# A change to a kernel

A Trainium2 kernel in Tile. Each change is traced through the code before it is run; then its result is given, and at the end why.

## The inputs

From the reference program:

~~~python
D_MODEL = 2048
BATCH = 1
SEQ = 256
DEPTH = 2
CHUNK = 64
EPS = 1e-6
D_POOL = D_MODEL // 2
POOL_WINDOWS = (2, 4, 8, 16)
N_POOL_GROUPS = len(POOL_WINDOWS)
POOL_GROUP = D_POOL // N_POOL_GROUPS
D_CONV = D_MODEL // 2
CONV_K = 31
D_AB_IN = D_POOL + 2 * D_CONV
D_SHORT = D_MODEL
SHORT_K = 3
D_FF = 4 * D_MODEL
N_EVEN = (DEPTH + 1) // 2
N_ODD = DEPTH // 2
DEPTH_2 = 1
N_ATT_HEADS = 8
HEAD_DIM = 128
ATT_WIDTH = N_ATT_HEADS * HEAD_DIM
MOBA_BLOCK = 256
MOBA_TOPK = 3
Q_CHUNK = 128
N_SGU_GROUPS = 8
SGU_GROUP_DIM = 128
SGU_WIDTH = N_SGU_GROUPS * SGU_GROUP_DIM
SGU_CHUNK = 128
IN_SPLITS = (ATT_WIDTH, ATT_WIDTH, ATT_WIDTH, ATT_WIDTH,
             SGU_WIDTH, SGU_WIDTH, SGU_WIDTH,
             D_MODEL, D_MODEL)
IN_WIDTH = 4 * ATT_WIDTH + 3 * SGU_WIDTH + 2 * D_MODEL
NEG_INF = -1e30
_drawn_inputs = setup_inputs
def setup_inputs(seed=0):
    out = dict(first_inputs(seed))
    for name, value in second_inputs(seed + 1).items():
        if name != "x":
            out[name + "_2"] = value
    return out
def setup_inputs(seed=0):
    import zlib
    import numpy as np
    out = dict(_drawn_inputs(seed))
    spreads = {}
    factors = {'ffn_pre_g': 2.84,
     'ffn_post_g': 3.299,
     'conv_ln_g': 4.443,
     'conv_ln_b': 5.141,
     'norm_g_2': 8.0,
     'q_norm_g_2': 30.011,
     'k_norm_g_2': 30.722,
     'sgu_norm_g_2': 27.69,
     'b_spatial_2': 5.959}
    for name, (base, spread) in spreads.items():
        noise = np.random.default_rng([zlib.crc32(name.encode()), seed]).standard_normal(out[name].shape)
        drawn = base * np.exp(spread * noise) if base else spread * noise
        out[name] = __import__('jax').numpy.asarray(drawn.astype(out[name].dtype))
    for name, factor in factors.items():
        out[name] = (out[name] * factor).astype(out[name].dtype)
    return out
~~~

## The kernel

This version passes the check below. Parts that the changes do not touch are left out, as marked.

~~~python
from collections import deque
import numpy as np
import concourse.bacc as bacc
import concourse.bass as bass
import concourse.tile as tile
from concourse import mybir
from concourse.bass_utils import run_bass_kernel_spmd
F32 = mybir.dt.float32
F32R = mybir.dt.float32r
AF = mybir.ActivationFunctionType
ALU = mybir.AluOpType
AX = mybir.AxisListType
P = 128
S = 256
D = 2048
KT = D // P
HALF = 1024
EPS = 1e-6
TAPS = 31
NB = 6
NRAW = 4
NTMP = 10
WINDOWS = (2, 4, 8, 16)
NEG = -1e30
def stream():
    out = []
    def fm(arr, units, grouped=False):
        if grouped:
            out.extend(("g4", arr, tuple(units[:4]), i) for i in range(8))
            units = units[4:]
        for u in units:
            out.extend(("fm", arr, u, h) for h in range(2))
    def ffn(l):
        def f1(c):
            fm(f"w1_{l}", [c * 8 + i for i in range(8)], grouped=(c == 0))
        def f2(c):
            out.extend(("w2", f"w2_{l}", c, d) for d in range(16))
        f1(0)
        for c in range(1, 8):
            f1(c)
            f2(c - 1)
        f2(7)
    fm("ab_in", [8 + b * 8 + j for j in range(7) for b in range(2)], grouped=True)
    out.extend(("raw", "ab_u", blk, i) for blk in range(2) for i in range(8))
    fm("ab_in", [15, 23])
    out.extend(("pool", "pool", 0, h) for h in range(2))
    for h in range(2):
        out.extend(("fm", "ab_out", d, h) for d in range(16))
    ffn(0)
    fm("sc_in", [b * 16 + j for j in range(16) for b in (1, 2, 0)], grouped=True)
    fm("sc_out", list(range(16)), grouped=True)
    ffn(1)
# ... lines 53 to 62 left out
VEC = {}
def _vec(name, n):
    VEC[name] = (sum(v[1] for v in VEC.values()), n)
# ... lines 66 to 69 left out
NV = sum(v[1] for v in VEC.values())
class Body:
    def __init__(self, tc, aps):
# ... lines 73 to 78 left out
        self.hooks, self.bg = deque(), deque()
        self.hold = False
        self.rate = 1
    def dma(self, upto):
        live = [j for j in self.halves if j >= self.cur and self.seq[j][0] == "raw"]
        while self.loaded < min(upto, self.n, min(live + [self.n]) + NRAW):
            t = self.rawp.tile([P, HALF], F32, name="raw", tag="raw")
            self.nc.sync.dma_start(t, self.a["w"][self.loaded])
            self.raws[self.loaded] = t
            self.loaded += 1
    def prep(self, upto):
        while self.prepped < min(upto, self.n):
            j = self.prepped
            self.dma(j + 1)
            if j not in self.raws:
                break
            raw = self.raws.pop(j)
            self.prepped += 1
            if self.seq[j][0] == "raw":
                self.halves[j] = raw
                self.dma(self.prepped + NRAW)
                continue
            h = self.hp.tile([P, HALF], F32R, name="wh", tag="wh")
            l = self.hp.tile([P, HALF], F32R, name="wl", tag="wl")
            self.nc.scalar.activation(h, raw, AF.Copy)
            self.nc.vector.tensor_tensor(l, raw, h.bitcast(F32), ALU.subtract)
            self.halves[j] = (h, l)
            if self.cur:
                self.dma(self.prepped + NRAW)
    def flush(self):
        todo, self.pending = self.pending, []
        for f in todo:
            rest = f()
            if callable(rest):
                self.waiting.append(rest)
        if not self.hold:
            todo, self.waiting = self.waiting, []
            for f in todo:
                f()
    def run_late(self):
        todo, self.late = self.late, []
        for f in todo:
            f()
    def take(self, key, n=1):
        for i in range(n):
            assert self.seq[self.cur + i][0] == key[0] and self.seq[self.cur + i][1] == key[1], (
                key, self.seq[self.cur + i])
        if self.hooks:
            self.hooks.popleft()()
        self.flush()
        self.prep(self.cur + NB)
        self.run_late()
        budget = n * self.rate
        while self.bg and budget > 0:
            budget -= self.bg.popleft()() or 0
        got = [self.halves.pop(self.cur + i) for i in range(n)]
        self.cur += n
        return got
    def mm(self, ps, wt, i, xs, k, first, last, wide=True):
        h, l = wt[0][:, i * P:(i + 1) * P], wt[1][:, i * P:(i + 1) * P]
        te = self.nc.tensor
        if wide:
            te.matmul(ps[:, 0:512], h, xs[:, k, 0:512], start=first, stop=False)
            te.matmul(ps[:, 256:512], l, xs[:, k, 0:256], start=False, stop=last)
        else:
            te.matmul(ps[:, 0:256], h, xs[:, k, 0:256], start=first, stop=False)
            te.matmul(ps[:, 0:256], h, xs[:, k, 256:512], start=False, stop=False)
            te.matmul(ps[:, 0:256], l, xs[:, k, 0:256], start=False, stop=last)
    def bank(self, name="ps"):
        return self.psp.tile([P, 512], F32, name=name, tag="ps")
    def unit(self, key, xs, evac, wide=True, nh=2, k0=0):
        got = self.take(key, nh)
        ps = self.bank()
        n = nh * 8
        for k in range(n):
            self.mm(ps, got[k // 8], k % 8, xs, k0 + k, k == 0, k == n - 1, wide)
        self.pending.append(lambda: evac(ps))
    def group(self, key, fill, evacs, wide=True, first=False):
        xs = self.xs
        if first:
            for k in range(0, KT, 2):
                self.nc.sync.dma_start(self.x[:, k:k + 2], self.a["x"][:, k:k + 2])
                fill(k)
                fill(k + 1)
                if k < 12:
                    self.prep(k // 2 + 1)
        ps = [self.bank() for _ in range(4)]
        for i in range(8):
            h, l = self.take(("g4", key[1]))[0]
            for e in range(2):
                k = 2 * i + e
                if not first:
                    fill(k)
                for u in range(4):
                    o = (e * 4 + u) * P
                    self.mm(ps[u], (h[:, o:o + P], l[:, o:o + P]), 0, xs, k, k == 0, k == KT - 1, wide)
        for u in range(4):
            self.pending.append(lambda u=u: evacs[u](ps[u]))
    def as_group(self, key, evac, fill=None):
        xs = self.xs
        ps = [self.bank() for _ in range(2)]
        te = self.nc.tensor
        for i in range(8):
# ... lines 182 to 195 left out
        ps = [self.bank() for _ in range(2)]
# ... lines 197 to 204 left out
    def tmp(self, name="tmp", w=S):
        return self.tp.tile([P, w], F32, name=name, tag="tmp")
    def small(self, n, name="sm"):
        return self.sp.tile([P, n], F32, name=name, tag=f"sm{n}", bufs={1: 2, 2: 14, 8: 16, 16: 6}[n])
    def v(self, name, i, n=1):
        o = VEC[name][0]
        return self.vec[:, o + i:o + i + n]
    def add_halves(self, out, ps):
        t = self.tmp("half")
        self.nc.scalar.activation(t, ps[:, 0:256], AF.Copy)
        self.nc.vector.tensor_tensor(out, ps[:, 256:512], t, ALU.add)
    def split(self, hi, lo, src):
        self.nc.scalar.activation(hi, src, AF.Copy)
        self.late.append(lambda: self.nc.vector.tensor_tensor(lo, src, hi.bitcast(F32), ALU.subtract))
    def stat(self, acc, src, k):
        if k == 0:
            self.nc.scalar.activation(acc, src, AF.Square)
        else:
            q = self.tmp("sq")
            self.nc.scalar.activation(q, src, AF.Square)
            self.nc.vector.tensor_tensor(acc, acc, q, ALU.add)
    def token_sums(self, tiles):
        ps = self.bank("ssq")
        n = len(tiles)
        for i, t in enumerate(tiles):
            for b in range(2):
                self.nc.tensor.matmul(ps[:, b:b + 1], t[:, b * P:(b + 1) * P], self.cst["ones"][:, 0:1],
                                      start=i == 0 and b == 0, stop=i == n - 1 and b == 1)
        return ps[:, 0:2]
    def rsqrt(self, ssq, n, w, name="rs", pool_tile=None):
        ve = self.nc.vector
        a, y, t = self.small(w), self.small(w), self.small(w)
        out = pool_tile if pool_tile is not None else self.small(w, name)
        ve.tensor_scalar(a, ssq, 1.0 / n, EPS, ALU.mult, ALU.add)
        self.nc.scalar.activation(t, a, AF.Sqrt)
        ve.reciprocal(y, t)
        u = self.small(w)
        ve.tensor_tensor(u, y, y, ALU.mult)
        w2 = self.small(w)
        ve.scalar_tensor_tensor(w2, u, -0.5, a, ALU.mult, ALU.mult)
        ve.scalar_tensor_tensor(out, w2, 1.5, y, ALU.add, ALU.mult)
        return out
    def bcast(self, col):
        dg = self.tmp("diag")
        for b in range(2):
            self.nc.vector.tensor_scalar(dg[:, b * P:(b + 1) * P], self.cst["ident"], col[:, b:b + 1], None, ALU.mult)
        ps = self.bank("bc")
        self.nc.tensor.matmul(ps[:, 0:256], self.cst["ones"], dg, start=True, stop=True)
        return ps[:, 0:256]
    def warm(self, func):
        d = self.small(1, "warm")
        self.nc.scalar.activation(d, self.cst["ones"][:, 0:1], func)
    def fill_plain(self, g):
        def fill(k):
            hi, lo = self.xs[:, k, 0:256], self.xs[:, k, 256:512]
            self.nc.scalar.activation(hi, self.x[:, k], AF.Copy, scale=g[:, k:k + 1])
            self.nc.vector.scalar_tensor_tensor(lo, self.x[:, k], g[:, k:k + 1], hi.bitcast(F32),
                                                ALU.mult, ALU.subtract)
        return fill
    def fill_post(self, rps, g):
        m, plain = self.m, self.fill_plain(g)
        def fill(k):
            t = self.tmp("upd")
            self.nc.vector.tensor_tensor(t, m[:, k], rps, ALU.mult)
            self.nc.vector.tensor_tensor(self.x[:, k], self.x[:, k], t, ALU.add)
            plain(k)
        return fill
    def prenorm_hooks(self, gap=1):
        acc = self.accp.tile([P, S], F32, name="acc", tag="acc")
        self.hold = True
        def h0():
            for k in range(KT):
                self.stat(acc, self.x[:, k], k)
        def h1():
            ssq = self.token_sums([acc])
            self.rsqrt(ssq, D, 2, pool_tile=self.rcol)
        def h2():
            ps = self.bcast(self.rcol)
            self.nc.scalar.activation(self.rbc, ps, AF.Copy)
            self.hold = False
        nop = [lambda: None] * gap
        self.hooks.extend([h0] + nop + [h1] + nop + [h2])
    def post_rms(self, tiles, fold=None):
        ssq = self.token_sums(tiles)
        ve = self.nc.vector
        if fold is None:
            return self.rsqrt(ssq, D, 2)
        f2 = self.small(2)
        ve.tensor_tensor(f2, fold, fold, ALU.mult)
        s2 = self.small(2)
        ve.tensor_tensor(s2, ssq, f2, ALU.mult)
        y = self.rsqrt(s2, D, 2)
        out = self.small(2)
        ve.tensor_tensor(out, y, fold, ALU.mult)
        return out
    def m_stat(self, d, g):
        m, gain = self.m, lambda: self.nc.scalar.activation(m[:, d], m[:, d], AF.Copy, scale=g[:, d:d + 1])
        if d == 0:
            self.acc = self.accp.tile([P, S], F32, name="acc", tag="acc")
            self.nc.scalar.activation(self.acc, m[:, d], AF.Square)
            gain()
            return
        q = self.tmp("sq")
        self.nc.scalar.activation(q, m[:, d], AF.Square)
        gain()
        if d == KT - 1:
            self.sq_last = q
            return
        self.late.append(lambda: self.nc.vector.tensor_tensor(self.acc, self.acc, q, ALU.add))
        if d == KT - 3:
            self.warm(AF.Sqrt)
    def end_phase(self, fold=None):
        self.flush()
        self.run_late()
        return self.bcast(self.post_rms([self.acc, self.sq_last], fold))
    def mixer0(self):
        nc, tc, xs, m = self.nc, self.tc, self.xs, self.m
        ve, sc, te = nc.vector, nc.scalar, nc.tensor
        with tc.tile_pool(name="l0", bufs=1) as p, tc.tile_pool(name="l0r", bufs=3) as pr:
            ut = p.tile([P, 2, 1024], F32, name="ut")
            win = p.tile([P, 4, 384], F32, name="win")
            nc.scalar.dma_start(win, self.a["win"])
            cv = p.tile([P, 8, S], F32, name="cv")
            xp = p.tile([P, 8, 512], F32R, name="xp")
            st = {}
            def ev_u(c):
                def f(ps):
                    for b in range(2):
                        sc.activation(ut[:, b, c * 512:(c + 1) * 512], ps[b], AF.Copy, scale=self.rcol[:, b:b + 1])
                return f
# ... lines 335 to 341 left out
            def ev_v(j):
                def f(ps):
                    t = pr.tile([P, TAPS - 1 + S], F32, name="vt", tag="vt", bufs=8)
                    st["v", j] = t
                    ve.memset(t[:, 0:TAPS - 1], 0.0)
                    ve.tensor_tensor(t[:, TAPS - 1:], ps[:, 0:256], self.rbc, ALU.mult)
                return f
            def ev_g(j):
                def f(ps):
                    t = st["v", j]
                    s, sg = self.tmp("gs"), self.tmp("sig")
                    ve.tensor_tensor(s, ps[:, 0:256], self.rbc, ALU.mult)
                    sc.activation(sg, s, AF.Sigmoid)
                    self.late.append(lambda: ve.tensor_tensor(t[:, TAPS - 1:], t[:, TAPS - 1:], sg, ALU.mult))
                    self.bg.append(lambda: tap0(j, t))
                    self.bg.extend([lambda k=k: tap(j, t, k) for k in range(1, TAPS)])
                    self.bg.append(lambda: total(j))
                    if j == 7:
                        self.bg.extend(norm)
                return f
            def tap0(j, t):
                ve.tensor_scalar(cv[:, j], t[:, 0:S], self.v("conv_w", j * TAPS), self.v("conv_b", j),
                                 ALU.mult, ALU.add)
                return 1
            def tap(j, t, k):
                ve.scalar_tensor_tensor(cv[:, j], t[:, k:k + S], self.v("conv_w", j * TAPS + k), cv[:, j],
                                        ALU.mult, ALU.add)
                return 1
            def total(j):
                if j == 0:
                    st["ln"] = self.lnp.tile([P, 512], F32, name="ln")
                te.matmul(st["ln"][:, 0:256], self.cst["ones"], cv[:, j], start=j == 0, stop=j == 7)
            def center(j):
                ve.scalar_tensor_tensor(cv[:, j], st["ln"][:, 0:256], -1.0 / 1024, cv[:, j], ALU.mult, ALU.add)
                q = st["q", j] = self.tmp("sq")
                sc.activation(q, cv[:, j], AF.Square)
                return 1
            def var(j):
                te.matmul(st["ln"][:, 256:512], self.cst["ones"], st["q", j], start=j == 0, stop=j == 7)
            def ln_rs():
                row = self.sp.tile([1, S], F32, name="row", tag="row")
                sc.activation(row, st["ln"][0:1, 256:512], AF.Copy)
                ps = self.bank("lnv")
                for b in range(2):
                    te.matmul(ps[:, b:b + 1], row[:, b * P:(b + 1) * P], self.cst["ones"][0:1, 0:1],
                              start=b == 0, stop=b == 1)
                st["rs"] = self.rsqrt(ps[:, 0:2], 1024, 2)
                return 4
            def ln_bc():
                st["rb"] = self.accp.tile([P, S], F32, name="lnr", tag="lnr")
                sc.activation(st["rb"], self.bcast(st["rs"]), AF.Copy)
                self.warm(AF.Silu)
                return 2
            def act(j):
                t, y = self.tmp("ln"), self.tmp("ys")
                ve.tensor_tensor(t, cv[:, j], st["rb"], ALU.mult)
                sc.activation(y, t, AF.Silu, bias=self.v("ln_b", j), scale=self.v("ln_g", j))
                self.split(xs[:, 8 + j, 0:256], xs[:, 8 + j, 256:512], y)
                return 2
            norm = [lambda: center(0)]
            for i in range(1, 8):
                norm += [lambda i=i: center(i), lambda i=i: var(i - 1)]
            norm += [lambda: var(7), ln_rs, ln_bc] + [lambda j=j: act(j) for j in range(8)]
            g = self.v("mix_pre", 0, 16)
            acc = self.accp.tile([P, S], F32, name="acc", tag="acc")
            plain = self.fill_plain(g)
            def fill(k):
                plain(k)
                self.stat(acc, self.x[:, k], k)
            key = ("fm", "ab_in")
            self.hold = True
            self.group(key, fill, [ev_v(0), ev_g(0), ev_v(1), ev_g(1)], wide=False, first=True)
            self.rsqrt(self.token_sums([acc]), D, 2, pool_tile=self.rcol)
            sc.activation(self.rbc, self.bcast(self.rcol), AF.Copy)
            self.hold = False
            self.rate = 3
            for j in range(2, 7):
                self.unit(key, xs, ev_v(j), wide=False)
                self.unit(key, xs, ev_g(j), wide=False)
            for k in range(KT):
                sc.activation(m[:, k], self.x[:, k], AF.Copy, scale=g[:, k:k + 1])
            self.rate = 10
            for c in range(2):
                self.raw_group(("raw", "ab_u"), m, ev_u(c))
            self.rate = 3
            self.unit(key, xs, ev_v(7), wide=False)
            self.unit(key, xs, ev_g(7), wide=False)
            for j in range(8):
                pool(j)
            got = self.take(("pool", "pool"), 2)
            def ev_pool(i, ps):
                t = self.tmp("mix")
# ... lines 434 to 447 left out
                def f(ps):
                    ve.tensor_tensor(m[:, d], m[:, d], ps[:, 0:256], ALU.add)
                    self.m_stat(d, self.v("mix_post", 0, 16))
# ... lines 451 to 463 left out
    def ffn(self, l, rps):
        nc, m = self.nc, self.m
        ve, sc = nc.vector, nc.scalar
        with self.tc.tile_pool(name=f"ffn{l}", bufs=2) as p:
            hid = {}
            def ev1(c, i):
                def f(ps):
                    if i == 0:
                        hid[c] = p.tile([P, 8, 512], F32R, name="hid", tag="hid")
                    s = p.tile([P, S], F32, name="s", tag="s", bufs=10)
                    self.add_halves(s, ps)
                    def rest():
                        a, q = self.tmp("relu"), self.tmp("a2")
                        ve.scalar_tensor_tensor(a, s, 0.0, self.rbc, ALU.max, ALU.mult)
                        sc.activation(q, a, AF.Square)
                        self.split(hid[c][:, i, 0:256], hid[c][:, i, 256:512], q)
                    return rest
                return f
            def f1(c, first=0):
                for i in range(first, 8):
                    self.unit(("fm", f"w1_{l}"), self.xs, ev1(c, i))
            def ev2(c, d):
                def f(ps):
                    if c == 0:
                        sc.activation(m[:, d], ps[:, 0:256], AF.Copy)
                    else:
                        ve.tensor_tensor(m[:, d], m[:, d], ps[:, 0:256], ALU.add)
                    ve.tensor_tensor(m[:, d], m[:, d], ps[:, 256:512], ALU.add)
                    if c == 7:
                        self.m_stat(d, self.v("ffn_post", 16 * l, 16))
                return f
            def f2(c):
                for d in range(16):
                    self.unit(("w2", f"w2_{l}"), hid[c], ev2(c, d), nh=1)
            fill = self.fill_post(rps, self.v("ffn_pre", 16 * l, 16))
            self.group(("fm", f"w1_{l}"), fill, [ev1(0, i) for i in range(4)])
            self.prenorm_hooks()
            f1(0, 4)
# ... lines 502 to 506 left out
    def mixer1(self, rps):
        nc, m, xs = self.nc, self.m, self.xs
        ve, sc = nc.vector, nc.scalar
        with self.tc.tile_pool(name="sc", bufs=4) as p:
            st = {}
            r2 = p.tile([P, S], F32, name="r2", bufs=1)
            def ev_c(j):
                def f(ps):
                    st["c", j] = p.tile([P, S], F32, name="c", tag="c")
                    self.add_halves(st["c", j], ps)
                return f
            def ev_u(j):
                def f(ps):
                    s = p.tile([P, S], F32, name="u", tag="u")
                    self.add_halves(s, ps)
                    ve.tensor_tensor(s, s, st["c", j], ALU.mult)
                    def rest():
                        if j == 0:
                            ve.tensor_tensor(r2, self.rbc, self.rbc, ALU.mult)
                        t = p.tile([P, 2 + S], F32, name="cu", tag="cu")
                        ve.memset(t[:, 0:2], 0.0)
                        ve.tensor_tensor(t[:, 2:], s, r2, ALU.mult)
                        o = st["o", j] = p.tile([P, S], F32, name="co", tag="co")
                        ve.tensor_scalar(o, t[:, 0:S], self.v("sc_w", 3 * j), None, ALU.mult)
                        for k in (1, 2):
                            ve.scalar_tensor_tensor(o, t[:, k:k + S], self.v("sc_w", 3 * j + k), o,
                                                    ALU.mult, ALU.add)
                    return rest
                return f
            def ev_b(j):
                def f(ps):
                    s = p.tile([P, S], F32, name="b", tag="b")
                    self.add_halves(s, ps)
                    return lambda: ve.tensor_tensor(m[:, j], s, st["o", j], ALU.mult)
# ... lines 541 to 545 left out
            self.prenorm_hooks()
            for e in evs[4:]:
                self.unit(key, xs, e)
            def ev_o(d):
                def f(ps):
                    self.add_halves(m[:, d], ps)
                    self.m_stat(d, self.v("mix_post", 16, 16))
                return f
            self.flush()
            self.run_late()
            key = ("fm", "sc_out")
            self.group(key, self.fill_split(m), [ev_o(d) for d in range(4)])
            for d in range(4, 16):
                self.unit(key, xs, ev_o(d))
            return self.end_phase(fold=self.rcol)
    def hybrid(self, rps):
        nc, tc, m, xs, cst = self.nc, self.tc, self.m, self.xs, self.cst
        ve, sc, te = nc.vector, nc.scalar, nc.tensor
        att, su = m[:, 0:8], m[:, 8:16]
        ss8 = lambda: self.small(8)
        scale = 128.0 ** -0.5
        st = {}
        pb = tc.tile_pool(name="b2", bufs=1)
        p0 = pb.__enter__()
        vb = p0.tile([P, 2, 1024], F32, name="vb")
        with tc.tile_pool(name="att", bufs=2) as p:
            qk = {w: p.tile([P, 8, S], F32, name=w, bufs=1) for w in "qk"}
            v = p.tile([P, 2, 1024], F32, name="v", bufs=1)
            def ev_qk(w, c):
                def f(ps):
                    t = [p.tile([P, 512], F32, name="tok", tag="tok", bufs=4) for _ in range(2)]
# ... lines 577 to 579 left out
                    for b in range(2):
                        q = p.tile([P, 512], F32, name="tsq", tag="tsq", bufs=1)
                        sc.activation(q, t[b], AF.Square)
                        ve.tensor_reduce(ss[:, 4 * b:4 * b + 4], q.rearrange("p (h d) -> p h d", h=4),
                                         AX.X, ALU.add)
                    def norm():
                        r8 = self.rcol[:, :, None].to_broadcast([P, 2, 4])
                        halves = lambda a: a.rearrange("p (b h) -> p b h", b=2)
# ... lines 588 to 607 left out
                def f(ps):
                    for b in range(2):
                        sc.activation(dst[:, b, c * 512:(c + 1) * 512], ps[b], AF.Copy,
                                      scale=self.rcol[:, b:b + 1])
                return f
            def scores(h):
# ... lines 614 to 616 left out
                t = p.tile([P, 384], F32, name="lg", tag="lg")
# ... lines 618 to 631 left out
            def turn_p(h):
# ... lines 633 to 635 left out
                t = st["pt", h] = p.tile([P, 384], F32, name="pt", tag="pt")
# ... lines 637 to 666 left out
        pxa = tc.tile_pool(name="xab", bufs=1)
        px = pxa.__enter__()
        xa = px.tile([P, 8, 512], F32R, name="xa")
        xb = px.tile([P, 8, 512], F32R, name="xb")
        with tc.tile_pool(name="sgu", bufs=1) as p:
            wt = p.tile([P, 8, P], F32, name="wt")
            bs = p.tile([P, 8, P], F32, name="bs")
# ... lines 674 to 677 left out
            ss = p.tile([P, 16], F32, name="ss")
# ... lines 679 to 681 left out
            def ssq_v(b, c):
                q = p.tile([P, 512], F32, name="q", tag="q")
# ... lines 684 to 692 left out
                ve.scalar_tensor_tensor(sl, sl, st["rs"][:, 8 * b + g:8 * b + g + 1], cst["gs"], ALU.mult, ALU.mult)
# ... lines 694 to 709 left out
            def ev_ub(j):
                def f(ps):
                    s = self.tmp("ub")
                    self.add_halves(s, ps)
                    ve.tensor_tensor(s, s, self.rbc, ALU.mult)
                    sc.activation(su[:, j], s, AF.Gelu_apprx_tanh)
                return f
            def ev_z(src, dst, j):
                def f(ps):
                    s, z = self.tmp("z"), self.tmp("sz")
                    self.add_halves(s, ps)
                    ve.tensor_tensor(s, s, self.rbc, ALU.mult)
                    sc.activation(z, s, AF.Silu)
                    def g():
                        ve.tensor_tensor(z, z, src[:, j], ALU.mult)
                        sc.activation(dst[:, j, 0:256], z, AF.Copy)
                        ve.tensor_tensor(dst[:, j, 256:512], z, dst[:, j, 0:256].bitcast(F32), ALU.subtract)
                    self.late.append(g)
# ... lines 728 to 741 left out
        with tc.tile_pool(name="gate", bufs=2) as p:
            def ev_gate(w):
                def f(ps):
                    s = self.tmp("g")
                    self.add_halves(s, ps)
                    ve.tensor_tensor(s, s, self.rbc, ALU.mult)
                    z = st["gate", w] = p.tile([P, S], F32, name="gate" + w, tag="gate" + w)
                    sc.activation(z, s, AF.Sigmoid)
                return f
            def ev_proj(w, d):
                def f(ps):
                    s = self.tmp("y")
                    self.add_halves(s, ps)
                    if w == "a":
                        ve.tensor_tensor(m[:, d], s, st["gate", w], ALU.mult)
                    else:
                        ve.tensor_tensor(s, s, st["gate", w], ALU.mult)
                        ve.tensor_tensor(m[:, d], m[:, d], s, ALU.add)
# ... lines 760 to 765 left out
            def ev_out(d):
                def f(ps):
                    t = p.tile([P, S], F32, name="res", tag="res", bufs=4)
                    ve.tensor_tensor(t, self.x[:, d], ps[:, 0:256], ALU.add)
                    ve.tensor_tensor(t, t, ps[:, 256:512], ALU.add)
                    nc.sync.dma_start(self.a["out"][:, d], t)
# ... lines 772 to 781 left out
    def drain(self):
        while self.bg:
            self.bg.popleft()()
        self.run_late()
    def fill_split(self, src):
        def fill(k):
            hi, lo = self.xs[:, k, 0:256], self.xs[:, k, 256:512]
            self.nc.scalar.activation(hi, src[:, k], AF.Copy)
            self.nc.vector.tensor_tensor(lo, src[:, k], hi.bitcast(F32), ALU.subtract)
        return fill
    def build(self):
        nc, tc, a = self.nc, self.tc, self.a
        with tc.tile_pool(name="base", bufs=1) as base, \
                tc.tile_pool(name="raw", bufs=NRAW) as self.rawp, \
                tc.tile_pool(name="wts", bufs=NB) as self.hp, \
                tc.tile_pool(name="tmp", bufs=NTMP) as self.tp, \
                tc.tile_pool(name="small", bufs=4) as self.sp, \
                tc.tile_pool(name="acc", bufs=2) as self.accp, \
                tc.tile_pool(name="ps", bufs=7, space=bass.MemoryType.PSUM) as self.psp, \
                tc.tile_pool(name="ln", bufs=1, space=bass.MemoryType.PSUM) as self.lnp:
            self.x = base.tile([P, KT, S], F32, name="x")
            self.m = base.tile([P, KT, S], F32, name="m")
            self.xs = base.tile([P, KT, 512], F32R, name="xs")
            self.vec = base.tile([P, NV], F32, name="vec")
            self.rbc = base.tile([P, S], F32, name="rbc")
            self.rcol = base.tile([P, 2], F32, name="rcol")
            cst = base.tile([P, NC], F32, name="cst")
            self.cst = {}
            o = 0
            for name, w in CST:
                self.cst[name] = cst[:, o:o + w]
                o += w
            nc.scalar.dma_start(self.vec, a["vec"])
            nc.scalar.dma_start(cst[:, 0:NSHAPE], a["cst"])
            for i, w in enumerate("qks"):
                nc.scalar.dma_start(self.cst["g" + w], a["rows"][i].partition_broadcast(P))
            rps = self.mixer0()
            rps = self.ffn(0, rps)
            rps = self.mixer1(rps)
            rps = self.ffn(1, rps)
            self.hybrid(rps)
CST = (("ident", P), ("ones", P), ("mask", 2 * P), ("gq", P), ("gk", P), ("gs", P))
NC = sum(w for _, w in CST)
NSHAPE = NC - 3 * P
# ... lines 826 to 838 left out
def columns(a):
    return np.asarray(a).reshape(-1, P).T
def weight_stream(i):
    def fm(w):
        kt, n = w.shape[0] // P, w.shape[1] // P
        return w.reshape(kt // 8, 8, P, n, P).transpose(3, 0, 2, 1, 4)
    in2 = i["w_in_2"][0]
    pw = i["pool_w"][0].reshape(2, 2, 2, P, 2, P)
    src = {"ab_in": fm(i["ab_w_in"][0]), "ab_out": fm(i["ab_w_out"][0]),
           "pool": pw.transpose(0, 3, 1, 4, 2, 5)[None],
           "sc_in": fm(i["sc_w_in"][0]), "sc_out": fm(i["sc_w_out"][0]),
           "in2": fm(in2), "pa": fm(i["w_proj_a_2"][0]), "pb": fm(i["w_proj_b_2"][0]),
           "out2": fm(i["w_out_2"][0])}
    by_row = {n: w.reshape(8, 2, P, -1, 512).transpose(3, 0, 2, 1, 4)
              for n, w in (("in2", in2), ("ab_u", i["ab_w_in"][0]))}
# ... lines 854 to 858 left out
    for j, (kind, name, a, b) in enumerate(seq):
        if kind == "g4":
            for q, u in enumerate(a):
                out[j].reshape(P, 2, 4, P)[:, :, q] = src[name][u, b // 4, :, 2 * (b % 4):2 * (b % 4) + 2]
            continue
        part = (by_row[name] if kind in ("as", "raw") else src[name])[a, b]
        out[j].reshape(part.shape)[...] = part
    return out
def arrays(i):
    x = i["x"][0].reshape(S, KT, P).transpose(2, 1, 0)
    cols = {"mix_pre": columns(i["mix_pre_g"]), "mix_post": columns(i["mix_post_g"]),
            "ffn_pre": columns(i["ffn_pre_g"]), "ffn_post": columns(i["ffn_post_g"]),
# ... lines 871 to 880 left out
def kernel(**inputs):
    ins = arrays({n: np.asarray(v) for n, v in inputs.items()})
    nc = bacc.Bacc("TRN2", target_bir_lowering=False, num_devices=1)
    aps = {n: nc.dram_tensor(f"{n}_dram", list(v.shape), mybir.dt.from_np(v.dtype), kind="ExternalInput").ap()
           for n, v in ins.items()}
    aps["out"] = nc.dram_tensor("out_dram", [P, KT, S], F32, kind="ExternalOutput").ap()
# ... lines 887 to 889 left out
    got = r.results[0]["out_dram"]
    return np.ascontiguousarray(got.transpose(2, 1, 0)).reshape(1, S, D)
~~~

## The check

Each version is built for the chip and then run in the instruction-level simulator with its race detector on. The run must end, and the outputs must be finite and agree with the reference within bounds. A version can fail by a data race, a semaphore race, a deadlock, NaN or inf, wrong values, a read of memory that it has not written, or a refusal by the build. The simulator fills memory that was never written with NaN and refuses most reads of bytes that still belong to an earlier tile. Tile gives a tile its slot at its first write; tiles of one tag take their slots in the order in which the code first writes them, while other ready work may be reordered; a deadlock over slots is found when the kernel is built.

## Change 1, to the kernel above

~~~diff
--- before.py
+++ after.py
@@ -19,6 +19,8 @@
 TAPS = 31
 NB = 6
 NRAW = 4
+VG_FIRST = 12
+VG_RAW = 3
 NTMP = 10
 WINDOWS = (2, 4, 8, 16)
 NEG = -1e30
@@ -40,9 +42,11 @@
             f1(c)
             f2(c - 1)
         f2(7)
-    fm("ab_in", [8 + b * 8 + j for j in range(7) for b in range(2)], grouped=True)
+    vg = [8 + b * 8 + j for j in range(8) for b in range(2)]
+    fm("ab_in", vg[:VG_FIRST], grouped=True)
     out.extend(("raw", "ab_u", blk, i) for blk in range(2) for i in range(8))
-    fm("ab_in", [15, 23])
+    fm("ab_in", vg[VG_FIRST:16 - VG_RAW])
+    out.extend(("raw", "ab_in", u, h) for u in vg[16 - VG_RAW:] for h in range(2))
     out.extend(("pool", "pool", 0, h) for h in range(2))
     for h in range(2):
         out.extend(("fm", "ab_out", d, h) for d in range(16))
@@ -83,7 +87,9 @@
         live = [j for j in self.halves if j >= self.cur and self.seq[j][0] == "raw"]
         while self.loaded < min(upto, self.n, min(live + [self.n]) + NRAW):
             t = self.rawp.tile([P, HALF], F32, name="raw", tag="raw")
-            self.nc.sync.dma_start(t, self.a["w"][self.loaded])
+            for o in range(0, HALF, HALF if self.loaded else HALF // 2):
+                sl = slice(o, o + (HALF if self.loaded else HALF // 2))
+                self.nc.sync.dma_start(t[:, sl], self.a["w"][self.loaded][:, sl])
             self.raws[self.loaded] = t
             self.loaded += 1
     def prep(self, upto):
@@ -100,8 +106,10 @@
                 continue
             h = self.hp.tile([P, HALF], F32R, name="wh", tag="wh")
             l = self.hp.tile([P, HALF], F32R, name="wl", tag="wl")
-            self.nc.scalar.activation(h, raw, AF.Copy)
-            self.nc.vector.tensor_tensor(l, raw, h.bitcast(F32), ALU.subtract)
+            for o in range(0, HALF, HALF if j else HALF // 2):
+                sl = slice(o, o + (HALF if j else HALF // 2))
+                self.nc.scalar.activation(h[:, sl], raw[:, sl], AF.Copy)
+                self.nc.vector.tensor_tensor(l[:, sl], raw[:, sl], h[:, sl].bitcast(F32), ALU.subtract)
             self.halves[j] = (h, l)
             if self.cur:
                 self.dma(self.prepped + NRAW)
@@ -151,17 +159,25 @@
         ps = self.bank()
         n = nh * 8
         for k in range(n):
-            self.mm(ps, got[k // 8], k % 8, xs, k0 + k, k == 0, k == n - 1, wide)
+            if key[0] == "raw":
+                self.nc.tensor.matmul(ps[:, 0:256], got[k // 8][:, k % 8 * P:(k % 8 + 1) * P], xs[:, k0 + k],
+                                      start=k == 0, stop=k == n - 1)
+            else:
+                self.mm(ps, got[k // 8], k % 8, xs, k0 + k, k == 0, k == n - 1, wide)
         self.pending.append(lambda: evac(ps))
-    def group(self, key, fill, evacs, wide=True, first=False):
+    def group(self, key, fill, evacs, wide=True, first=None):
         xs = self.xs
         if first:
             for k in range(0, KT, 2):
                 self.nc.sync.dma_start(self.x[:, k:k + 2], self.a["x"][:, k:k + 2])
                 fill(k)
                 fill(k + 1)
-                if k < 12:
+                if k < 2 * NB:
                     self.prep(k // 2 + 1)
+                if k == 6:
+                    self.load_consts()
+                for e in range(2 if k else 0):
+                    first(k - 2 + e)
         ps = [self.bank() for _ in range(4)]
         for i in range(8):
             h, l = self.take(("g4", key[1]))[0]
@@ -172,6 +188,8 @@
                 for u in range(4):
                     o = (e * 4 + u) * P
                     self.mm(ps[u], (h[:, o:o + P], l[:, o:o + P]), 0, xs, k, k == 0, k == KT - 1, wide)
+            if first and i == 5:
+                first(KT)
         for u in range(4):
             self.pending.append(lambda u=u: evacs[u](ps[u]))
     def as_group(self, key, evac, fill=None):
@@ -231,19 +249,55 @@
                 self.nc.tensor.matmul(ps[:, b:b + 1], t[:, b * P:(b + 1) * P], self.cst["ones"][:, 0:1],
                                       start=i == 0 and b == 0, stop=i == n - 1 and b == 1)
         return ps[:, 0:2]
-    def rsqrt(self, ssq, n, w, name="rs", pool_tile=None):
+    def rsqrt0(self, ssq, n, w):
         ve = self.nc.vector
-        a, y, t = self.small(w), self.small(w), self.small(w)
-        out = pool_tile if pool_tile is not None else self.small(w, name)
+        a, t, y = self.small(w), self.small(w), self.small(w)
         ve.tensor_scalar(a, ssq, 1.0 / n, EPS, ALU.mult, ALU.add)
         self.nc.scalar.activation(t, a, AF.Sqrt)
+        ve.tensor_scalar(a, a, -0.5, None, ALU.mult)
         ve.reciprocal(y, t)
+        return y, a
+    def newton(self, y, a, out, w):
+        ve = self.nc.vector
         u = self.small(w)
-        ve.tensor_tensor(u, y, y, ALU.mult)
-        w2 = self.small(w)
-        ve.scalar_tensor_tensor(w2, u, -0.5, a, ALU.mult, ALU.mult)
-        ve.scalar_tensor_tensor(out, w2, 1.5, y, ALU.add, ALU.mult)
+        if w == 2:
+            for b in range(2):
+                ve.tensor_scalar(u[:, b:b + 1], a[:, b:b + 1], y[:, b:b + 1], y[:, b:b + 1], ALU.mult, ALU.mult)
+        else:
+            ve.tensor_tensor(u, y, y, ALU.mult)
+            ve.tensor_tensor(u, u, a, ALU.mult)
+        ve.scalar_tensor_tensor(out, u, 1.5, y, ALU.add, ALU.mult)
         return out
+    def rsqrt(self, ssq, n, w, out=None):
+        y, a = self.rsqrt0(ssq, n, w)
+        return self.newton(y, a, self.small(w) if out is None else out, w)
+    def rsqrt_bcast(self, ssq, n, fold=None):
+        nc, ve = self.nc, self.nc.vector
+        if fold is not None:
+            f2, s2 = self.small(2), self.small(2)
+            ve.tensor_tensor(f2, fold, fold, ALU.mult)
+            ve.tensor_tensor(s2, ssq, f2, ALU.mult)
+            ssq = s2
+        y, a = self.rsqrt0(ssq, n, 2)
+        y0 = y
+        if fold is not None:
+            y0 = self.small(2)
+            ve.tensor_tensor(y0, y, fold, ALU.mult)
+        dg = self.dgp.tile([P, 512], F32R, name="dg", tag="dg")
+        ps = self.bank("bc")
+        for b in range(2):
+            nc.scalar.activation(dg[:, b * P:(b + 1) * P], self.cst["ident"], AF.Copy, scale=y0[:, b:b + 1])
+        nc.tensor.matmul(ps[:, 0:256], self.ones_r, dg[:, 0:256], start=True, stop=False)
+        out = self.newton(y, a, self.small(2), 2)
+        if fold is not None:
+            y1 = self.small(2)
+            ve.tensor_tensor(y1, out, fold, ALU.mult)
+            out = y1
+        for b in range(2):
+            ve.scalar_tensor_tensor(dg[:, 256 + b * P:384 + b * P], self.cst["ident"], out[:, b:b + 1],
+                                    dg[:, b * P:(b + 1) * P].bitcast(F32), ALU.mult, ALU.subtract)
+        nc.tensor.matmul(ps[:, 0:256], self.ones_r, dg[:, 256:512], start=False, stop=True)
+        return ps[:, 0:256]
     def bcast(self, col):
         dg = self.tmp("diag")
         for b in range(2):
@@ -277,26 +331,13 @@
                 self.stat(acc, self.x[:, k], k)
         def h1():
             ssq = self.token_sums([acc])
-            self.rsqrt(ssq, D, 2, pool_tile=self.rcol)
+            self.rsqrt(ssq, D, 2, out=self.rcol)
         def h2():
             ps = self.bcast(self.rcol)
             self.nc.scalar.activation(self.rbc, ps, AF.Copy)
             self.hold = False
         nop = [lambda: None] * gap
         self.hooks.extend([h0] + nop + [h1] + nop + [h2])
-    def post_rms(self, tiles, fold=None):
-        ssq = self.token_sums(tiles)
-        ve = self.nc.vector
-        if fold is None:
-            return self.rsqrt(ssq, D, 2)
-        f2 = self.small(2)
-        ve.tensor_tensor(f2, fold, fold, ALU.mult)
-        s2 = self.small(2)
-        ve.tensor_tensor(s2, ssq, f2, ALU.mult)
-        y = self.rsqrt(s2, D, 2)
-        out = self.small(2)
-        ve.tensor_tensor(out, y, fold, ALU.mult)
-        return out
     def m_stat(self, d, g):
         m, gain = self.m, lambda: self.nc.scalar.activation(m[:, d], m[:, d], AF.Copy, scale=g[:, d:d + 1])
         if d == 0:
@@ -316,14 +357,13 @@
     def end_phase(self, fold=None):
         self.flush()
         self.run_late()
-        return self.bcast(self.post_rms([self.acc, self.sq_last], fold))
+        return self.rsqrt_bcast(self.token_sums([self.acc, self.sq_last]), D, fold)
     def mixer0(self):
         nc, tc, xs, m = self.nc, self.tc, self.xs, self.m
         ve, sc, te = nc.vector, nc.scalar, nc.tensor
         with tc.tile_pool(name="l0", bufs=1) as p, tc.tile_pool(name="l0r", bufs=3) as pr:
             ut = p.tile([P, 2, 1024], F32, name="ut")
             win = p.tile([P, 4, 384], F32, name="win")
-            nc.scalar.dma_start(win, self.a["win"])
             cv = p.tile([P, 8, S], F32, name="cv")
             xp = p.tile([P, 8, 512], F32R, name="xp")
             st = {}
@@ -353,9 +393,12 @@
                     ve.tensor_tensor(s, ps[:, 0:256], self.rbc, ALU.mult)
                     sc.activation(sg, s, AF.Sigmoid)
                     self.late.append(lambda: ve.tensor_tensor(t[:, TAPS - 1:], t[:, TAPS - 1:], sg, ALU.mult))
-                    self.bg.append(lambda: tap0(j, t))
-                    self.bg.extend([lambda k=k: tap(j, t, k) for k in range(1, TAPS)])
-                    self.bg.append(lambda: total(j))
+                    if j % 2 == 0:
+                        return
+                    pair = ((j - 1, st["v", j - 1]), (j, t))
+                    self.bg.extend([lambda a=a: tap0(*a) for a in pair])
+                    self.bg.extend([lambda k=k, a=a: tap(*a, k) for k in range(1, TAPS) for a in pair])
+                    self.bg.extend([lambda a=a: total(a[0]) for a in pair])
                     if j == 7:
                         self.bg.extend(norm)
                 return f
@@ -371,61 +414,71 @@
                 if j == 0:
                     st["ln"] = self.lnp.tile([P, 512], F32, name="ln")
                 te.matmul(st["ln"][:, 0:256], self.cst["ones"], cv[:, j], start=j == 0, stop=j == 7)
+            def mean():
+                st["mean"] = self.accp.tile([P, S], F32, name="mean", tag="lnr")
+                sc.activation(st["mean"], st["ln"][:, 0:256], AF.Copy, scale=1.0 / 1024)
+                self.warm(AF.Sqrt)
+                return 1
             def center(j):
-                ve.scalar_tensor_tensor(cv[:, j], st["ln"][:, 0:256], -1.0 / 1024, cv[:, j], ALU.mult, ALU.add)
+                ve.tensor_tensor(cv[:, j], cv[:, j], st["mean"], ALU.subtract)
                 q = st["q", j] = self.tmp("sq")
                 sc.activation(q, cv[:, j], AF.Square)
                 return 1
             def var(j):
                 te.matmul(st["ln"][:, 256:512], self.cst["ones"], st["q", j], start=j == 0, stop=j == 7)
             def ln_rs():
-                row = self.sp.tile([1, S], F32, name="row", tag="row")
+                row = self.sp.tile([1, S], F32, name="row", tag="row", bufs=1)
                 sc.activation(row, st["ln"][0:1, 256:512], AF.Copy)
                 ps = self.bank("lnv")
                 for b in range(2):
                     te.matmul(ps[:, b:b + 1], row[:, b * P:(b + 1) * P], self.cst["ones"][0:1, 0:1],
                               start=b == 0, stop=b == 1)
-                st["rs"] = self.rsqrt(ps[:, 0:2], 1024, 2)
-                return 4
-            def ln_bc():
                 st["rb"] = self.accp.tile([P, S], F32, name="lnr", tag="lnr")
-                sc.activation(st["rb"], self.bcast(st["rs"]), AF.Copy)
+                sc.activation(st["rb"], self.rsqrt_bcast(ps[:, 0:2], 1024), AF.Copy)
                 self.warm(AF.Silu)
-                return 2
+                return 6
             def act(j):
                 t, y = self.tmp("ln"), self.tmp("ys")
                 ve.tensor_tensor(t, cv[:, j], st["rb"], ALU.mult)
                 sc.activation(y, t, AF.Silu, bias=self.v("ln_b", j), scale=self.v("ln_g", j))
                 self.split(xs[:, 8 + j, 0:256], xs[:, 8 + j, 256:512], y)
                 return 2
-            norm = [lambda: center(0)]
+            norm = [mean, lambda: center(0)]
             for i in range(1, 8):
                 norm += [lambda i=i: center(i), lambda i=i: var(i - 1)]
-            norm += [lambda: var(7), ln_rs, ln_bc] + [lambda j=j: act(j) for j in range(8)]
+            norm += [lambda: var(7), ln_rs] + [lambda j=j: act(j) for j in range(8)]
             g = self.v("mix_pre", 0, 16)
             acc = self.accp.tile([P, S], F32, name="acc", tag="acc")
             plain = self.fill_plain(g)
-            def fill(k):
-                plain(k)
-                self.stat(acc, self.x[:, k], k)
+            def stats(k):
+                if k == 0:
+                    self.warm(AF.Sqrt)
+                if k < KT:
+                    self.stat(acc, self.x[:, k], k)
+                    return
+                for k in (KT - 2, KT - 1):
+                    self.stat(acc, self.x[:, k], k)
+                sc.activation(self.ones_r, self.cst["ones"], AF.Copy)
+                self.rsqrt(self.token_sums([acc]), D, 2, out=self.rcol)
+                sc.activation(self.rbc, self.bcast(self.rcol), AF.Copy)
+                self.warm(AF.Sigmoid)
             key = ("fm", "ab_in")
-            self.hold = True
-            self.group(key, fill, [ev_v(0), ev_g(0), ev_v(1), ev_g(1)], wide=False, first=True)
-            self.rsqrt(self.token_sums([acc]), D, 2, pool_tile=self.rcol)
-            sc.activation(self.rbc, self.bcast(self.rcol), AF.Copy)
-            self.hold = False
+            raw = ("raw", "ab_in")
+            evs = [e(j) for j in range(8) for e in (ev_v, ev_g)]
+            self.group(key, plain, evs[:4], wide=False, first=stats)
             self.rate = 3
-            for j in range(2, 7):
-                self.unit(key, xs, ev_v(j), wide=False)
-                self.unit(key, xs, ev_g(j), wide=False)
+            for e in evs[4:VG_FIRST]:
+                self.unit(key, xs, e, wide=False)
             for k in range(KT):
                 sc.activation(m[:, k], self.x[:, k], AF.Copy, scale=g[:, k:k + 1])
+            nc.sync.dma_start(win, self.a["win"])
             self.rate = 10
             for c in range(2):
                 self.raw_group(("raw", "ab_u"), m, ev_u(c))
-            self.rate = 3
-            self.unit(key, xs, ev_v(7), wide=False)
-            self.unit(key, xs, ev_g(7), wide=False)
+            for i, e in enumerate(evs[VG_FIRST:]):
+                is_raw = VG_FIRST + i >= 16 - VG_RAW
+                self.rate = 8 if is_raw else 3
+                self.unit(raw if is_raw else key, m if is_raw else xs, e, wide=False)
             for j in range(8):
                 pool(j)
             got = self.take(("pool", "pool"), 2)
@@ -484,6 +537,9 @@
                     self.unit(("fm", f"w1_{l}"), self.xs, ev1(c, i))
             def ev2(c, d):
                 def f(ps):
+                    if c == 7 and d == 15:
+                        ve.tensor_tensor(m[:, d], m[:, d], ps[:, 0:256], ALU.add)
+                        return self.m_stat(d, self.v("ffn_post", 16 * l, 16))
                     if c == 0:
                         sc.activation(m[:, d], ps[:, 0:256], AF.Copy)
                     else:
@@ -494,7 +550,7 @@
                 return f
             def f2(c):
                 for d in range(16):
-                    self.unit(("w2", f"w2_{l}"), hid[c], ev2(c, d), nh=1)
+                    self.unit(("w2", f"w2_{l}"), hid[c], ev2(c, d), nh=1, wide=(c, d) != (7, 15))
             fill = self.fill_post(rps, self.v("ffn_pre", 16 * l, 16))
             self.group(("fm", f"w1_{l}"), fill, [ev1(0, i) for i in range(4)])
             self.prenorm_hooks()
@@ -548,7 +604,10 @@
                 self.unit(key, xs, e)
             def ev_o(d):
                 def f(ps):
-                    self.add_halves(m[:, d], ps)
+                    if d == 15:
+                        sc.activation(m[:, d], ps[:, 0:256], AF.Copy)
+                    else:
+                        self.add_halves(m[:, d], ps)
                     self.m_stat(d, self.v("mix_post", 16, 16))
                 return f
             self.flush()
@@ -556,7 +615,7 @@
             key = ("fm", "sc_out")
             self.group(key, self.fill_split(m), [ev_o(d) for d in range(4)])
             for d in range(4, 16):
-                self.unit(key, xs, ev_o(d))
+                self.unit(key, xs, ev_o(d), wide=d < 15)
             return self.end_phase(fold=self.rcol)
     def hybrid(self, rps):
         nc, tc, m, xs, cst = self.nc, self.tc, self.m, self.xs, self.cst
@@ -568,6 +627,8 @@
         pb = tc.tile_pool(name="b2", bufs=1)
         p0 = pb.__enter__()
         vb = p0.tile([P, 2, 1024], F32, name="vb")
+        for i, w in enumerate("qks"):
+            nc.sync.dma_start(cst["g" + w], self.a["rows"][i].partition_broadcast(P))
         with tc.tile_pool(name="att", bufs=2) as p:
             qk = {w: p.tile([P, 8, S], F32, name=w, bufs=1) for w in "qk"}
             v = p.tile([P, 2, 1024], F32, name="v", bufs=1)
@@ -789,6 +850,10 @@
             self.nc.scalar.activation(hi, src[:, k], AF.Copy)
             self.nc.vector.tensor_tensor(lo, src[:, k], hi.bitcast(F32), ALU.subtract)
         return fill
+    def load_consts(self):
+        nc, a = self.nc, self.a
+        nc.sync.dma_start(self.cst_all[:, 0:NSHAPE], a["cst"])
+        nc.sync.dma_start(self.vec[:, 32:], a["vec"][:, 32:])
     def build(self):
         nc, tc, a = self.nc, self.tc, self.a
         with tc.tile_pool(name="base", bufs=1) as base, \
@@ -797,6 +862,7 @@
                 tc.tile_pool(name="tmp", bufs=NTMP) as self.tp, \
                 tc.tile_pool(name="small", bufs=4) as self.sp, \
                 tc.tile_pool(name="acc", bufs=2) as self.accp, \
+                tc.tile_pool(name="dg", bufs=1) as self.dgp, \
                 tc.tile_pool(name="ps", bufs=7, space=bass.MemoryType.PSUM) as self.psp, \
                 tc.tile_pool(name="ln", bufs=1, space=bass.MemoryType.PSUM) as self.lnp:
             self.x = base.tile([P, KT, S], F32, name="x")
@@ -805,16 +871,14 @@
             self.vec = base.tile([P, NV], F32, name="vec")
             self.rbc = base.tile([P, S], F32, name="rbc")
             self.rcol = base.tile([P, 2], F32, name="rcol")
-            cst = base.tile([P, NC], F32, name="cst")
+            self.cst_all = cst = base.tile([P, NC], F32, name="cst")
             self.cst = {}
+            self.ones_r = base.tile([P, P], F32R, name="ones_r")
             o = 0
             for name, w in CST:
                 self.cst[name] = cst[:, o:o + w]
                 o += w
-            nc.scalar.dma_start(self.vec, a["vec"])
-            nc.scalar.dma_start(cst[:, 0:NSHAPE], a["cst"])
-            for i, w in enumerate("qks"):
-                nc.scalar.dma_start(self.cst["g" + w], a["rows"][i].partition_broadcast(P))
+            nc.scalar.dma_start(self.vec[:, 0:32], a["vec"][:, 0:32])
             rps = self.mixer0()
             rps = self.ffn(0, rps)
             rps = self.mixer1(rps)
@@ -861,7 +925,7 @@
             for q, u in enumerate(a):
                 out[j].reshape(P, 2, 4, P)[:, :, q] = src[name][u, b // 4, :, 2 * (b % 4):2 * (b % 4) + 2]
             continue
-        part = (by_row[name] if kind in ("as", "raw") else src[name])[a, b]
+        part = (by_row[name] if name in by_row and kind != "fm" else src[name])[a, b]
         out[j].reshape(part.shape)[...] = part
     return out
 def arrays(i):
~~~

### Trace

1. The hunks in order, as alterations only.
   - Constants: `VG_FIRST = 12`, `VG_RAW = 3`.
   - `stream`: v/g units are listed in `vg` (16 entries). Twelve go before `ab_u`, one `fm` after it, then three of the new kind `("raw", "ab_in", u, h)`.
   - `dma`/`prep`: half 0 is loaded and split in two column pieces (tags raw, wh, wl).
   - `unit`: a raw branch with one F32 matmul per k.
   - `group`: `first` is now a callable; it adds `load_consts` at k == 6, `first(k - 2 + e)` in the loop and `first(KT)` at i == 5.
   - `rsqrt` is split into `rsqrt0`, `newton` and `rsqrt_bcast` (new pool dg, new tile `ones_r`, a ps-tag bank); `post_rms` is removed.
   - `mixer0`: the `win` load moves later, conv taps run in pairs, a `mean` tile takes tag lnr, `row` gets bufs=1, and `stats` replaces the statistics in fill.
   - `ffn` and `mixer1`: the last unit uses wide=False.
   - `hybrid`: the gq/gk/gs rows load there.
   - `load_consts` is new. `build` drops the early loads of `cst` and of `vec` beyond column 32.
   - `weight_stream`: another choice between `by_row` and `src`.

2. Stream against use. `vg[:12]` grouped gives 8 g4 halves plus units 4..11, two halves each; `for e in evs[4:VG_FIRST]` takes those eight units. Then come 16 `ab_u` halves and `vg[12:13]`. With i = 0, `VG_FIRST + i >= 13` is false, so key `fm`; i = 1, 2, 3 give raw. These match the stream, and `take` asserts both fields. For `ab_in`, which is not in `by_row`, `part` comes from `src`, in the layout that `got[k // 8][:, k % 8 * P:...]` slices. `ab_u` and the `as` kind still come from `by_row`. The tables agree.

3. Do the raw halves overrun the four raw slots? At the first raw unit, `min(live)` is `cur`, so `loaded` stops at `cur + 4`. Halves `cur` and `cur+1` are present, and their matmuls are traced before the next `take` pops the limit forward. The tile for `cur+4` takes the slot of `cur` only once `cur` has left `halves`, so loading is bounded by `min(live + [self.n]) + NRAW`. The moving operand is `m`, F32, filled for all k by `sc.activation(m[:, k], ...)` before `raw_group`. Both operands are F32 in SBUF and the output is 256 columns of one bank.

4. Half 0 in pieces: o = 0 and 512, slices [0:512) and [512:1024). Each piece writes `h` before `l` reads it, and together they cover all 1024 columns. Later halves take one trip.

5. Now the reordered constants. In `build` the passing kernel wrote `cst[:, 0:NSHAPE]` before `mixer0`. The changed `build` issues only `nc.scalar.dma_start(self.vec[:, 0:32], ...)`. The one printed writer of `ident`, `ones` and `mask` is now `nc.sync.dma_start(self.cst_all[:, 0:NSHAPE], a["cst"])` in `load_consts`, whose call is `if k == 6: self.load_consts()`. Which reads of `cst` come earlier? Trips of the first loop in `group`:
   - k = 0: x DMA, `fill(0)`, `fill(1)`, `prep(1)`; `range(2 if k else 0)` is empty, so `first` is not called.
   - k = 2: x DMA, fills, `prep(2)`; k is not 6; then `first(0)` and `first(1)`.
   - k = 4: `first(2)`, `first(3)`.
   - k = 6: `load_consts()`, then `first(4)`, `first(5)`.

   `first` is `stats`, and `stats(0)` begins `if k == 0: self.warm(AF.Sqrt)`. `warm` is `self.nc.scalar.activation(d, self.cst["ones"][:, 0:1], func)`. This ACTIVATE at k = 2 reads column 0 of `ones`, in the tile `cst`, two trips before the first write.

6. Can something unseen have written `ones` by then? The tile is created in `build`, after the omitted `__init__` lines have run. The omitted lines of `mixer0` sit in the `pool` closures and past the group; none lies between the tile's creation and the k = 2 trip. `prep`, `dma` and `fill_plain` write only raw/wh/wl, x and xs. The hooks queue holds only what `prenorm_hooks` adds, which first runs in `ffn`, and `take` has not yet been called. So no earlier write exists.

7. Could reordering put the load first? The dependency follows code order: a later write to bytes already read is a write after a read, so the load is held behind that ACTIVATE, never ahead of it. A tile also receives its slot at its first write, and at this read `cst` has had none. The source bytes are therefore never-written memory on every schedule. Sqrt of it goes only to the scratch `d`, tag sm1, which nobody consumes, so the outputs would not show it; the read itself is the fault.

8. Is `vec[:, 32:]` also read early? `g = self.v("mix_pre", 0, 16)` is used by the fills from k = 0. The VEC order is left out, so whether mix_pre lies within 0:32 cannot be shown here. `conv_w` and the rest are read only in later `take` calls, after k == 6. The gq/gk/gs rows are loaded at the start of `hybrid`; the printed use of `cst["gs"]` is below that.

9. `rsqrt_bcast`: `ones_r` is written in `stats(KT)`, at i == 5 of the first group, before `ln_rs` or any `end_phase`. `dg` hi is written by ScalarE as F32R and lo by VectorE; the two matmuls cover the same columns 0:256 with start on the first only. By the Trainium skill's page on PSUM, the flagged first matmul clears the bank's bits and the second adds, so hi and lo sum. The fold path takes f2, s2, a, t, y, y0, u, out, y1: nine sm2 tiles against 14.

10. `first(KT)` at i == 5 ends by writing `rbc`. `ev_v(0)` and `ev_g(0)` run in the next `flush`, after the group, so the dropped `hold` leaves no early reader. Within `take`, `run_late` precedes `bg`, so the gating multiply of both members of a pair comes before `tap0`.

11. The `ln` bank: totals 0..7 finish and `mean` copies columns 0:256 before `var(0)` flags a new start in the same bank. Tag lnr has two slots, for `mean` and `rb`. The `q` tile lives across one `center`, well within ten tmp slots.

12. The narrow last units: with wide=False all three products land in columns 0:256, and the evacuations for d == 15 read only those columns. Space changes by +2048 (dg) + 512 (ones_r) − 3072 (three fewer `row` buffers), a small net saving.

13. Weighing: the stream, slots, PSUM groups and widths hold up. One fault remains, and it is independent of schedule: `self.warm(AF.Sqrt)` in `stats(0)`, reached at k = 2, reads `cst["ones"]`, while its only load is traced at k == 6. It comes near the very start of the kernel, ahead of anything else. The forecast is a failure as a read of unwritten memory; NaN noted on the way in `d` is the nearest other name for it.

Verdict before the run: it reads memory that it has not written, or goes out of bounds (chance of passing: 5 in 100).

### Result

The version read memory that it had not written, or went out of bounds.

~~~text
RuntimeError: Attempt to read data for sbuf tensor cst_88 (id: 12) accessed memory that's uninitialized
~~~

## Trying a fix

Step 5 of the trace found this fault: `cst_88` is the tile `cst`, and `self.warm(AF.Sqrt)` in `stats(0)` reads its `ones` column at k == 2. The warm-up must follow `load_consts()` at k == 6; `stats(4)` is the first call after it, so the deferred load stays.

~~~diff
--- before.py
+++ after.py
@@ -452,5 +452,5 @@
             plain = self.fill_plain(g)
             def stats(k):
-                if k == 0:
+                if k == 4:
                     self.warm(AF.Sqrt)
                 if k < KT:
~~~

In the k == 6 trip the `cst` load is traced before `first(4)`, so the warm-up now depends on a finished write, and every other printed read of `ident` or `ones` is later still. No tile or byte is added. ScalarE may wait for that load, but the load needs nothing from later ScalarE work, so no cycle forms. The remaining risk is a second fault hidden by this early stop, such as the left-out VEC order putting `mix_pre` beyond column 32. Chance of passing: 87 in 100.

The patched version passed the check.

The run confirms that moving the warm-up to `stats(4)` removes the unwritten read and that the 32-column split of `vec` holds in the check; the patched version was not run on a chip. The patch cures the fault and keeps the deferred load. It gives up the warm-up at k == 2, which now waits for the `cst` load. A warm-up placed after the write of `acc` in `stats(0)` could instead read a column of `acc`; in its old place, before that write, it would again read unwritten memory. No run tested that.

## Why change 1 failed

The deciding rule, no read of unwritten memory, is the checker's, as the message shows. It holds for a scratch activation whose result nobody uses.

The line in `warm` also stands in the passing kernel. There, `nc.scalar.dma_start(cst[:, 0:NSHAPE], a["cst"])` was issued in `build` before `mixer0`.

On a chip the code suggests no damage to the outputs (not run): `d` is consumed by nobody and the call only brings in a table early.

The trace in hindsight. Step 5 decided it, by running the loop trip by trip. Steps 6 and 7 shut out an unseen earlier writer and a load moved ahead of the read. The counts recompute: 2048 + 512 − 3072 is a saving of 512 bytes, and nine sm2 tiles stand against 14. Two details are loose: in step 10 `first(KT)` ends with `self.warm(AF.Sigmoid)`, after the write of `rbc`, and in step 8 not all the rest of `vec` is read inside `take`, since the `ffn_pre` gains are read by `fill(k)` in `group`; both come after k == 6.

Step 8 left open whether `mix_pre` lies in `vec[:, 0:32]`, because the VEC order is not printed. The patched version keeps that split and passes, which settles it for the check. Step 2's remark on the `as` kind, and step 6's on the omitted lines, rested partly on left-out lines; the pass agrees with the first, and the message, which finds `cst` unwritten, with the second.

To carry over. When a change moves a constant's load from the start of a kernel into a loop, run the first trips and list every reader of that constant, including warm-up activations whose result is thrown away, against the trip that issues the load.
